# A change to a kernel

A Trainium2 kernel in raw Bass for eight cores. Each change is traced through the code before it is run; then its result is given, and at the end why.

## The reference

~~~python
import jax, jax.numpy as jnp
from jax import lax
import numpy as np
D_MODEL = 2048
BATCH = 8
SEQ = 2048
DEPTH = 4
HEAD_DIM = 128
DIL_GROUPS = ((128, 1), (512, 4), (2048, 16))
HEADS_PER_GROUP = 4
N_ATTN_HEADS = HEADS_PER_GROUP * len(DIL_GROUPS)
ATTN_WIDTH = N_ATTN_HEADS * HEAD_DIM
ATTN_OUT_WIDTH = HEADS_PER_GROUP * HEAD_DIM
BAND_BLOCK = 64
NEG_INF = -1e30
CONV_WIDTH = D_MODEL // 2
CONV_KERNEL = 31
N_MEM = 256
X_HEADS = 4
X_HEAD_DIM = D_MODEL // X_HEADS
D_FF = -(-8 * D_MODEL // (3 * 256)) * 256
IN_WIDTH = 2 * CONV_WIDTH + 3 * ATTN_WIDTH + 2 * D_MODEL
EPS = 1e-6
kernel_name = "hybrid_conformer_dilated_encoder"
def rms_norm(x, g):
    xf = x.astype(jnp.float32)
    y = xf * lax.rsqrt(jnp.mean(xf * xf, axis=-1, keepdims=True) + EPS)
    return (y * g.astype(jnp.float32)).astype(x.dtype)
def layer_norm(x, g, b):
    xf = x.astype(jnp.float32)
    mu = jnp.mean(xf, axis=-1, keepdims=True)
    var = jnp.mean(jnp.square(xf - mu), axis=-1, keepdims=True)
    y = (xf - mu) * lax.rsqrt(var + EPS)
    return (y * g.astype(jnp.float32) + b.astype(jnp.float32)).astype(x.dtype)
def alibi_slopes(n):
    return jnp.exp2(-8.0 * (jnp.arange(n, dtype=jnp.float32) + 1.0) / n)
def conformer_conv_branch(u, w_dw, b_dw, ln_g, ln_b):
    a, gate = jnp.split(u, 2, axis=-1)
    h = a * jax.nn.sigmoid(gate)
    pad = CONV_KERNEL // 2
    h = lax.conv_general_dilated(
        h, w_dw[:, None, :].astype(h.dtype), window_strides=(1,), padding=[(pad, pad)],
        dimension_numbers=("NWC", "WIO", "NWC"), feature_group_count=h.shape[-1]) + b_dw
    h = layer_norm(h, ln_g, ln_b)
    return jax.nn.silu(h)
def dilated_window_attention(q, k, v, window, dilation, slopes):
    B, S, H, Dh = q.shape
    half = window // (2 * dilation)
    L = S // dilation
    nb = -(-L // BAND_BLOCK)
    Lp = nb * BAND_BLOCK
    def to_sub(t):
        return t.reshape(B, L, dilation, H, Dh).transpose(0, 2, 3, 1, 4).astype(jnp.float32)
    qs = jnp.pad(to_sub(q), ((0, 0), (0, 0), (0, 0), (0, Lp - L), (0, 0)))
    kv_pad = ((0, 0), (0, 0), (0, 0), (BAND_BLOCK, Lp - L + BAND_BLOCK), (0, 0))
    kp = jnp.pad(to_sub(k), kv_pad)
    vp = jnp.pad(to_sub(v), kv_pad)
    qb = qs.reshape(B, dilation, H, nb, BAND_BLOCK, Dh)
    def band(t):
        return jnp.concatenate(
            [t[:, :, :, o:o + Lp].reshape(B, dilation, H, nb, BAND_BLOCK, Dh)
             for o in (0, BAND_BLOCK, 2 * BAND_BLOCK)], axis=4)
    kb = band(kp)
    vb = band(vp)
    jq = jnp.arange(Lp).reshape(nb, BAND_BLOCK)
    jk = (jnp.arange(nb)[:, None] * BAND_BLOCK
          + jnp.arange(3 * BAND_BLOCK)[None, :] - BAND_BLOCK)
    rel = jk[:, None, :] - jq[:, :, None]
    valid = (jnp.abs(rel) <= half) & (jk[:, None, :] >= 0) & (jk[:, None, :] < L)
    dist = (dilation * jnp.abs(rel)).astype(jnp.float32)
    s = jnp.einsum("brhnqd,brhnkd->brhnqk", qb, kb) * (Dh ** -0.5)
    s = s - slopes[:, None, None, None] * dist
    s = jnp.where(valid, s, NEG_INF)
    m = jnp.max(s, axis=-1, keepdims=True)
    p = jnp.exp(s - m)
    den = jnp.sum(p, axis=-1, keepdims=True)
    o = jnp.einsum("brhnqk,brhnkd->brhnqd", p, vb) / den
    lse = (m + jnp.log(den))[..., 0]
    o = o.reshape(B, dilation, H, Lp, Dh)[:, :, :, :L].transpose(0, 3, 1, 2, 4).reshape(B, S, H, Dh)
    lse = lse.reshape(B, dilation, H, Lp)[:, :, :, :L].transpose(0, 3, 1, 2).reshape(B, S, H)
    return o, lse
def dilated_mixture_branch(q, k, v):
    B, S, _ = q.shape
    q = q.reshape(B, S, N_ATTN_HEADS, HEAD_DIM)
    k = k.reshape(B, S, N_ATTN_HEADS, HEAD_DIM)
    v = v.reshape(B, S, N_ATTN_HEADS, HEAD_DIM)
    slopes = alibi_slopes(N_ATTN_HEADS)
    outs, lses = [], []
    for g, (window, dilation) in enumerate(DIL_GROUPS):
        hs = slice(g * HEADS_PER_GROUP, (g + 1) * HEADS_PER_GROUP)
        o, lse = dilated_window_attention(q[:, :, hs], k[:, :, hs], v[:, :, hs],
                                          window, dilation, slopes[hs])
        outs.append(o)
        lses.append(lse)
    alpha = jax.nn.softmax(jnp.stack(lses, axis=0), axis=0)
    y = jnp.sum(alpha[..., None] * jnp.stack(outs, axis=0), axis=0)
    return y.reshape(B, S, ATTN_OUT_WIDTH).astype(v.dtype)
def memory_cross_attention(h, memn, w_cq, w_ck, w_cv, w_co):
    B, S, _ = h.shape
    M = memn.shape[1]
    q = (h @ w_cq).reshape(B, S, X_HEADS, X_HEAD_DIM)
    k = (memn @ w_ck).reshape(B, M, X_HEADS, X_HEAD_DIM)
    v = (memn @ w_cv).reshape(B, M, X_HEADS, X_HEAD_DIM)
    s = jnp.einsum("bshd,bmhd->bhsm", q.astype(jnp.float32), k.astype(jnp.float32)) * (X_HEAD_DIM ** -0.5)
    p = jax.nn.softmax(s, axis=-1)
    o = jnp.einsum("bhsm,bmhd->bshd", p, v.astype(jnp.float32)).astype(h.dtype)
    return o.reshape(B, S, D_MODEL) @ w_co
def swiglu_ffn(h, w_gate, w_up, w_down):
    return (jax.nn.silu(h @ w_gate) * (h @ w_up)) @ w_down
def setup_inputs(seed: int = 0) -> dict:
    key = jax.random.key(seed)
    ks = jax.random.split(key, 24)
    f32 = jnp.float32
    def w(k, shape, fan_in):
        return jax.random.normal(k, shape, f32) * (fan_in ** -0.5)
    def gain(k, shape):
        return 1.0 + 0.02 * jax.random.normal(k, shape, f32)
    def bias(k, shape):
        return 0.02 * jax.random.normal(k, shape, f32)
    L = DEPTH
    return {
        "x": jax.random.normal(ks[0], (BATCH, SEQ, D_MODEL), f32),
        "mem": jax.random.normal(ks[1], (BATCH, N_MEM, D_MODEL), f32),
        "w_in": w(ks[2], (L, D_MODEL, IN_WIDTH), D_MODEL),
        "w_dw": w(ks[3], (L, CONV_KERNEL, CONV_WIDTH), CONV_KERNEL),
        "b_dw": bias(ks[4], (L, CONV_WIDTH)),
        "conv_ln_g": gain(ks[5], (L, CONV_WIDTH)),
        "conv_ln_b": bias(ks[6], (L, CONV_WIDTH)),
        "w_conv_out": w(ks[7], (L, CONV_WIDTH, D_MODEL), CONV_WIDTH),
        "w_attn_proj": w(ks[8], (L, ATTN_OUT_WIDTH, D_MODEL), ATTN_OUT_WIDTH),
        "w_o": w(ks[9], (L, D_MODEL, D_MODEL), D_MODEL),
        "g_mix_pre": gain(ks[10], (L, D_MODEL)),
        "g_mix_post": gain(ks[11], (L, D_MODEL)),
        "g_mem": gain(ks[12], (L, D_MODEL)),
        "w_cq": w(ks[13], (L, D_MODEL, D_MODEL), D_MODEL),
        "w_ck": w(ks[14], (L, D_MODEL, D_MODEL), D_MODEL),
        "w_cv": w(ks[15], (L, D_MODEL, D_MODEL), D_MODEL),
        "w_co": w(ks[16], (L, D_MODEL, D_MODEL), D_MODEL),
        "g_x_pre": gain(ks[17], (L, D_MODEL)),
        "g_x_post": gain(ks[18], (L, D_MODEL)),
        "w_ffn_gate": w(ks[19], (L, D_MODEL, D_FF), D_MODEL),
        "w_ffn_up": w(ks[20], (L, D_MODEL, D_FF), D_MODEL),
        "w_ffn_down": w(ks[21], (L, D_FF, D_MODEL), D_FF),
        "g_ffn_pre": gain(ks[22], (L, D_MODEL)),
        "g_ffn_post": gain(ks[23], (L, D_MODEL)),
    }
def reference(x, mem, w_in, w_dw, b_dw, conv_ln_g, conv_ln_b, w_conv_out, w_attn_proj, w_o,
              g_mix_pre, g_mix_post, g_mem, w_cq, w_ck, w_cv, w_co, g_x_pre, g_x_post,
              w_ffn_gate, w_ffn_up, w_ffn_down, g_ffn_pre, g_ffn_post):
    c0 = 2 * CONV_WIDTH
    c1 = c0 + ATTN_WIDTH
    c2 = c1 + ATTN_WIDTH
    c3 = c2 + ATTN_WIDTH
    c4 = c3 + D_MODEL
    for l in range(DEPTH):
        h = rms_norm(x, g_mix_pre[l])
        z = h @ w_in[l]
        u_conv, q, k, v, ga, gb = jnp.split(z, [c0, c1, c2, c3, c4], axis=-1)
        y_conv = conformer_conv_branch(u_conv, w_dw[l], b_dw[l], conv_ln_g[l], conv_ln_b[l]) @ w_conv_out[l]
        y_attn = dilated_mixture_branch(q, k, v) @ w_attn_proj[l]
        merged = jax.nn.sigmoid(ga) * y_conv + jax.nn.sigmoid(gb) * y_attn
        x = x + rms_norm(merged @ w_o[l], g_mix_post[l])
        h = rms_norm(x, g_x_pre[l])
        memn = rms_norm(mem, g_mem[l])
        x = x + rms_norm(memory_cross_attention(h, memn, w_cq[l], w_ck[l], w_cv[l], w_co[l]), g_x_post[l])
        h = rms_norm(x, g_ffn_pre[l])
        x = x + rms_norm(swiglu_ffn(h, w_ffn_gate[l], w_ffn_up[l], w_ffn_down[l]), g_ffn_post[l])
    return x
~~~

## The kernel

This version passes the check below. Parts that the changes do not touch are left out, as marked.

~~~python
import contextlib
import numpy as np
import concourse.bass as bass
import concourse.mybir as mybir
from concourse.bass_utils import run_bass_kernel_spmd
F32 = mybir.dt.float32
BF16 = mybir.dt.bfloat16
AF = mybir.ActivationFunctionType
ALU = mybir.AluOpType
D = 2048
SEQ = 2048
NMEM = 256
# ... lines 13 to 20 left out
class Op:
    __slots__ = ("eng", "fn", "deps", "signal", "val", "is_dma", "sem", "epoch", "extra_wait", "end")
    def __init__(self, eng, fn, is_dma, epoch):
        self.eng = eng
        self.fn = fn
        self.deps = []
        self.signal = is_dma
        self.val = None
        self.is_dma = is_dma
        self.sem = None
        self.epoch = epoch
        self.extra_wait = None
class Sched:
    def __init__(self):
        self.ops = {e: [] for e in ENGS}
        self.last_w = {}
        self.readers = {}
        self.epoch = 0
        self.free = {e: 0.0 for e in ENGS}
        self.dma_free = 0.0
# ... lines 41 to 54 left out
    def time(self, o, dma, us):
# ... lines 56 to 59 left out
        if dma:
# ... lines 61 to 68 left out
    def op(self, eng, fn, reads=(), writes=(), dma=False, us=1.1):
        o = Op(eng, fn, dma, self.epoch)
        deps = {}
        for r in reads:
            w = self.last_w.get(r)
            if w is not None:
                deps[id(w)] = w
        for r in writes:
            w = self.last_w.get(r)
            if w is not None:
                deps[id(w)] = w
            for rd in self.readers.get(r, ()):
                deps[id(rd)] = rd
        for d in deps.values():
            if d is o:
                continue
            if d.eng == "pe" and eng == "pe" and not d.is_dma and not dma:
                continue
            d.signal = True
            o.deps.append(d)
        self.time(o, dma, us)
        for r in writes:
            self.last_w[r] = o
            self.readers[r] = []
        for r in reads:
            self.readers.setdefault(r, []).append(o)
        self.ops[eng].append(o)
        return o
# ... lines 97 to 119 left out
                    o.sem = esem[(e, o.epoch)]
        block = stack.enter_context(nc.Block())
        def replay(e):
            def body(eng):
                seen = {}
                for o in self.ops[e]:
                    waits = []
                    if o.extra_wait is not None:
                        waits.append(o.extra_wait)
                    for d in o.deps:
                        waits.append((d.sem, d.val))
                    for (s, v) in waits:
                        key = id(s)
                        if seen.get(key, 0) >= v:
                            continue
                        seen[key] = v
                        eng.wait_ge(s, v)
                    inst = o.fn(eng)
                    if o.signal:
                        inst.then_inc(o.sem, 16 if o.is_dma else 1)
            return body
        block.tensor(replay("pe"))
        block.scalar(replay("act"))
        block.vector(replay("dve"))
        block.gpsimd(replay("pool"))
        block.sync(replay("sp"))
KB = 1024
NTU = 128
NT = SEQ // NTU
NSLOT = 5
LOOK = 40.0
HA_OFF = 0
RING_OFF = 64 * KB
R0 = RING_OFF + NSLOT * 4 * KB
R_KB = 121
ARENA_BYTES = R0 + R_KB * KB
MM = 0.216
def mask_index(hd, o):
    g = hd // 4
    if g < 2:
# ... lines 160 to 168 stand in the diff
        self.slot = None
class Item:
    __slots__ = ("run", "us", "pieces", "fence")
    def __init__(self, run, us, pieces, fence):
        self.run = run
        self.us = us
        self.pieces = pieces
        self.fence = fence
def O(eng, fn, reads=(), writes=(), dma=False, us=1.1):
    return (eng, fn, reads, writes, dma, us)
class Chain:
    def __init__(self, stages, tag, gates=None):
        self.stages = stages
        self.pos = 0
        self.gates = dict(gates or {})
        self.tag = tag
    def done(self):
        return self.pos >= len(self.stages)
class Background:
    def __init__(self, S):
        self.S = S
        self.chains = []
        self.look = {"act": 3.0, "dve": 3.0, "pool": 3.0, "sp": 2.0, "pe": 0.0}
        self.back = {"act": 4.0, "dve": 5.0, "pool": 6.0, "sp": 4.0, "pe": 0.0}
    def add(self, chain):
        self.chains.append(chain)
        return chain
    def gate(self, c):
        g = c.gates.get(c.pos)
        if g is None:
            return None
        if not g.done():
            return g
        del c.gates[c.pos]
        return None
    def ready(self, c):
        o = c.stages[c.pos][0]
        return self.S.ready(o[2], o[3])
    def issue(self, c):
        for o in c.stages[c.pos]:
# ... lines 209 to 223 left out
    def need(self, tags):
        while True:
            left = [c for c in self.chains if c.tag in tags and not c.done()]
            if not left:
                break
            best = None
            for c in left:
                g = self.gate(c)
                while g is not None:
                    c = g
                    g = self.gate(c)
                r = self.ready(c)
                if best is None or r < best[0]:
                    best = (r, c)
            self.issue(best[1])
        self.chains = [c for c in self.chains if not c.done()]
def build_program(depth=DEPTH):
    nc = bass.Bass("TRN2", target_bir_lowering=False)
    L = depth
    def dram(name, shape, kind, dt=F32):
        return nc.dram_tensor(name, list(shape), dt, kind=kind).ap()
    xT_in = dram("xT", [NT, 128, 16 * NTU], "ExternalInput")
    memT_in = dram("memT", [D, NMEM], "ExternalInput")
    w_in_t = dram("w_in", [L * 84, 128, 16, 128], "ExternalInput")
    w_co_t = dram("w_conv_out", [L * 16, 128, 8, 128], "ExternalInput")
    w_ap_t = dram("w_attn_proj", [L * 16, 128, 4, 128], "ExternalInput")
    w_o_t = dram("w_o", [L * 16, 128, 16, 128], "ExternalInput")
    w_cq_t = dram("w_cq", [L * 16, 128, 16, 128], "ExternalInput")
    w_ck_t = dram("w_ck", [L * 16, 128, 16, 128], "ExternalInput")
    w_cv_t = dram("w_cv", [L * 16, 128, 16, 128], "ExternalInput")
    w_cx_t = dram("w_co", [L * 16, 128, 4, 512], "ExternalInput")
    w_fg_t = dram("w_ffn_gate", [L * 44, 128, 16, 128], "ExternalInput")
    w_fu_t = dram("w_ffn_up", [L * 44, 128, 16, 128], "ExternalInput")
    w_fd_t = dram("w_ffn_down", [L * 16, 128, 44, 128], "ExternalInput")
    NTAP = 8 * NSH * PH
    w_dw_t = dram("w_dw", [L * 8, 128, NTAP + 8], "ExternalInput")
    vecs_in = dram("vecs", [128, L * NV], "ExternalInput")
    mask_in = dram("masks", [128, 29 * 128 + 16], "ExternalInput")
    outT = dram("outT", [NT, 128, 16 * NTU], "ExternalOutput")
    xs = dram("xs_scratch", [NT, 128, 16 * NTU], "Internal")
# ... lines 264 to 269 stand in the diff
    st = contextlib.ExitStack()
    with st:
        arena = st.enter_context(nc.sbuf_tensor("arena", [128, ARENA_BYTES // 2], BF16))
        VEC = st.enter_context(nc.sbuf_tensor("vec", [128, L * NV], F32))
        ONES = st.enter_context(nc.sbuf_tensor("ones", [128, 128], BF16))
        M16 = st.enter_context(nc.sbuf_tensor("m16", [128, 16], BF16))
        IDN = st.enter_context(nc.sbuf_tensor("idn", [128, 128], BF16))
        XST = st.enter_context(nc.sbuf_tensor("xst", [128, 16], F32))
        EPST = st.enter_context(nc.sbuf_tensor("epst", [128, 1], F32))
        PS = st.enter_context(nc.psum_tensor("ps", [128, 4096], F32))
        def banks(b, n, off=0):
            return PS[:, b * 512 + off: b * 512 + off + n]
        def pk(*bs):
            return [("ps", b) for b in bs]
        def keys(off, nbytes):
            return [("A", k) for k in range(off // 512, (off + nbytes - 1) // 512 + 1)]
        def av(off, nbytes, dt=BF16):
            assert off + nbytes <= ARENA_BYTES, (off, nbytes)
            v = arena[:, off // 2: (off + nbytes) // 2]
            if dt == F32:
                v = v.bitcast(F32)
            return v, keys(off, nbytes)
        def rv(off_kb, kb, dt=BF16):
            assert off_kb + kb <= R_KB, (off_kb, kb)
            return av(R0 + int(off_kb * KB), int(kb * KB), dt)
        def rk(off_kb, kb):
            return keys(R0 + int(off_kb * KB), int(kb * KB))
        HA = arena[:, 0: 32768].rearrange("p (c n) -> p c n", c=16)
        def ha_keys(t0=0, t1=SEQ):
            return [("HA", k) for k in range(t0 // NTU, (t1 - 1) // NTU + 1)]
        S.op("sp", lambda e: e.dma_start(out=VEC[:], in_=vecs_in), writes=["vec"], dma=True)
        S.op("dve", lambda e: e.memset(ONES[:], 1.0), writes=["ones"])
        S.op("dve", lambda e: e.memset(EPST[:], EPS), writes=["eps"])
        S.op("pool", lambda e: e.dma_start(out=M16[:], in_=mask_in[:, 28 * 128:28 * 128 + 16]), writes=["m16"], dma=True)
        S.op("pool", lambda e: e.dma_start(out=IDN[:], in_=mask_in[:, 28 * 128 + 16:29 * 128 + 16]), writes=["idn"], dma=True)
        def vec(l, idx, c):
            o = l * NV + idx * 16 + c
            return VEC[:, o:o + 1]
        def cvec(l, idx, cc):
            o = l * NV + 112 + idx * 8 + cc
            return VEC[:, o:o + 1]
        G_MIX_PRE, G_MIX_POST, G_MEM, G_X_PRE, G_X_POST, G_FFN_PRE, G_FFN_POST = range(7)
        BG = Background(S)
        items = []
        def add(run, us=0.0, pieces=(), fence=False):
# ... lines 315 to 321 left out
        def root(ra, src, reads, keys, scale, us):
            return [O("act", lambda e: e.activation(out=ra, in_=src, func=AF.Ln, scale=scale, bias=EPST[:]),
                      reads + ["eps"], keys, us=us + 0.6),
                    O("act", lambda e: e.activation(out=ra, in_=ra, func=AF.Exp, scale=-0.5), keys, keys, us=us)]
        def y_stat(tag, ry):
# ... lines 327 to 333 left out
            return BG.add(Chain([[O("pe", mm, abk + ["ones"], pbs, us=0.5)] + root(ra, banks(6, 1024), pbs, rkk, 1.0 / D, 1.1)], tag))
        def tile_chain(tag, t, buf, yr, l, g_pre, x_src, x_dst, prev, stat, final=False, gain="pool", slot=0, pre=False):
# ... lines 336 to 363 left out
            if not final:
                rxa, rxk = RX[slot]
                ssp = banks(7, NTU, slot % 4 * NTU)
# ... lines 367 to 389 left out
            return BG.add(Chain(stages, tag, gates))
        def ubuf(a_kb, b_kb=None):
            return rv(a_kb, 8, F32), rv(a_kb + 8 if b_kb is None else b_kb, 8, F32)
        def tags(name, t0, t1):
            return {(name, t) for t in range(t0, t1)}
        def evac_y(l, g_post, yi, m, t0, n, b0, ysb, sqb):
# ... lines 396 to 398 left out
            src = banks(b0, n)
# ... lines 400 to 402 left out
            S.op("act", lambda e: e.activation(out=YS[:, 0:n], in_=src, func=AF.Copy, scale=vec(l, g_post, m)),
# ... lines 404 to 406 left out
            if m == 0:
                S.op("act", lambda e: e.activation(out=acc, in_=src, func=AF.Square), reads=pk(*nb), writes=acck)
            else:
                S.op("act", lambda e: e.activation(out=SQ[:, 0:n], in_=src, func=AF.Square), reads=pk(*nb), writes=sqk)
            S.op("act", lambda e: e.dma_start(out=ys[yi][tl:tl + nt, :, m * NTU:(m + 1) * NTU].rearrange("t p n -> p t n"),
                                              in_=YS[:, 0:n].rearrange("p (t n) -> p t n", t=nt)),
                 reads=ysk, writes=[("ys", yi, m, t) for t in range(tl, tl + nt)], dma=True, us=1.8)
            if 0 < m < 15:
                S.op("pool", lambda e: e.tensor_tensor(out=acc, in0=acc, in1=SQ[:, 0:n], op=ALU.add), reads=acck + sqk, writes=acck, us=2.4)
            elif m == 15:
                BG.need({"s1", "s2", "s3"})
# ... lines 418 to 423 left out
        def half_mm(p, rhs_fn, rkeys, kcn, b0, k0=0, ktot=None):
            ktot = kcn if ktot is None else ktot
            wv = p.view
            for q0 in range(0, kcn, 8):
                q1 = min(q0 + 8, kcn)
# ... lines 429 to 434 left out
                S.op("pe", mm, reads=p.keys + rkeys, writes=pk(b0, b0 + 1), us=2 * (q1 - q0) * MM)
                if q1 < kcn:
                    BG.step()
# ... lines 438 to 445 left out
        AO3 = [rv(32 + 8 * i, 8)[0].rearrange("p (c n) -> p c n", c=4) for i in range(2)]
        AOF = rv(32, 16)[0].rearrange("p (h c n) -> p h c n", h=2, c=4)
        MEMN, mn_k = rv(113, 8)
        MEMN3 = MEMN.rearrange("p (c n) -> p c n", c=16)
        KXV, kxv_k = rv(105, 8)
        KXV3 = KXV.rearrange("p (c n) -> p c n", c=16)
        KVST = [rv(101, 2), rv(103, 2)]
        MASK, mask_k = rv(94, 7)
        def mem_norm(l, after):
            MEMF, mf_k = rv(82, 8, F32)
            MSQ, ms_k = rv(90, 4)
            RM, rm_k = rv(94, 0.5, F32)
            M3 = MEMF.rearrange("p (c n) -> p c n", c=16)
            Q3 = MSQ.rearrange("p (c n) -> p c n", c=16)
            prev = after
            for q in range(2):
                qs = slice(q * 128, (q + 1) * 128)
                def ss(e):
                    for c in range(16):
                        i = e.matmul(banks(6, 128), lhsT=ONES[:], rhs=Q3[:, c, :], start=(c == 0), stop=(c == 15))
                    return i
                def mk(h, qs=qs):
                    def f(e):
                        for c in range(8 * h, 8 * h + 8):
                            i = e.scalar_tensor_tensor(out=MEMN3[:, c, qs], in0=M3[:, c, :], scalar=vec(l, G_MEM, c), in1=RM,
                                                       op0=ALU.mult, op1=ALU.mult)
                        return i
                    return [O("dve", f, mf_k + rm_k + ["vec"], mn_k, us=2.9)]
                prev = BG.add(Chain([
                    [O("sp", lambda e, qs=qs: e.dma_start(out=M3, in_=memT_in.rearrange("(c p) n -> p c n", p=128)[:, :, qs]),
                       (), mf_k, True, 4.0)],
                    [O("act", lambda e: e.activation(out=MSQ, in_=MEMF, func=AF.Square), mf_k, ms_k, us=2.0)],
                    [O("pe", ss, ms_k + ["ones"], pk(6), us=0.95)] + root(RM, banks(6, 128), pk(6), rm_k, 1.0 / D, 0.4), mk(0), mk(1)],
                    ("mem", l), {0: prev} if prev is not None else {}))
        def glu_stage(l):
            SIG = [rv(48 + 2 * i, 2) for i in range(2)]
            UST = [rv(52 + 2 * i, 2) for i in range(2)]
            CU = [rv(56 + 4.5 * i, 4.5) for i in range(2)]
            DG = [rv(65 + 5 * i, 5) for i in range(2)]
            CO = [rv(75 + 2 * i, 2) for i in range(2)]
# ... lines 486 to 493 stand in the diff
                us, usk = UST[par]
                def run_g():
                    b0 = next_pair()
                    half_mm(gp, ha_rhs(hf), half_ha(hf), 16, b0)
                    S.op("act", lambda e: e.activation(out=sg, in_=banks(b0, 1024), func=AF.Sigmoid), reads=pk(b0, b0 + 1), writes=sgk)
                def run_a():
                    b1 = next_pair()
                    half_mm(ap_, ha_rhs(hf), half_ha(hf), 16, b1)
                    S.op("dve", lambda e: e.tensor_tensor(
                        out=us.rearrange("p (q a) -> p q a", q=PH), in0=banks(b1, 1024).rearrange("p (a q) -> p q a", q=PH),
                        in1=sg.rearrange("p (a q) -> p q a", q=PH), op=ALU.mult), reads=pk(b1, b1 + 1) + sgk, writes=usk)
                    S.op("sp", lambda e: e.dma_start(out=ud[cc][:, :, hf * 128:(hf + 1) * 128], in_=us.rearrange("p (q a) -> p q a", q=PH)),
                         reads=usk, writes=[("ud", cc, hf)], dma=True)
                add(run_g, 32 * MM, (gp,))
                add(run_a, 32 * MM, (ap_,))
            co_ctr = [0]
            def cu3(cc):
                return CU[cc % 2][0][:, 0:8 * 260].rearrange("p (g a) -> p g a", g=8)
            def conv_load(cc):
                u3, uk = cu3(cc), CU[cc % 2][1]
                w, wk = WT[cc % 2]
                S.op("sp", lambda e: e.dma_start(out=w[:, 0:NTAP + 8], in_=w_dw_t[l * 8 + cc]), writes=wk, dma=True, us=0.7)
                S.op("dve", lambda e: e.memset(u3[:, :, 0:2], 0.0), writes=uk, us=0.1)
                S.op("dve", lambda e: e.memset(u3[:, :, 258:260], 0.0), writes=uk, us=0.1)
                for p in range(PH):
                    S.op("sp", lambda e, p=p: e.dma_start(out=u3[16 * p:16 * (p + 1), :, 2:258],
                                                          in_=ud[cc].rearrange("(g c) q a -> q c g a", c=16)[p]),
                         reads=[("ud", cc, 0), ("ud", cc, 1)] + uk, writes=[("CU", cc % 2, p)], dma=True, us=0.25)
            def conv_taps(cc):
                w, wk = WT[cc % 2]
                nv = 4 * NSH * PH
                for h4 in range(2):
                    dg, dgk = DG[h4]
                    S.op("dve", lambda e, dg=dg, h4=h4: e.tensor_tensor(
                        out=dg.rearrange("p (v c) -> p v c", c=16), in0=M16[:].unsqueeze(1).broadcast_to([128, nv, 16]),
                        in1=w[:, h4 * nv:(h4 + 1) * nv].unsqueeze(2).broadcast_to([128, nv, 16]), op=ALU.mult),
                        reads=["m16"] + wk, writes=dgk, us=2.9)
            def conv_run(cc, h4):
                u3 = cu3(cc)
                ukk = CU[cc % 2][1] + [("CU", cc % 2, p) for p in range(PH)]
# ... lines 534 to 536 left out
                def cmm(e):
                    d4 = dg.rearrange("p (g s m) -> p g s m", g=4, s=NSH)
                    for g in range(4):
                        for s in range(NSH):
                            i = e.matmul(banks(b0, 256, g * 256), lhsT=d4[:, g, s, :],
                                         rhs=u3[:, h4 * 4 + g, s:s + 256], start=(s == 0), stop=(s == NSH - 1))
# ... lines 543 to 550 left out
                for q in range(PH):
                    S.op("sp", lambda e, q=q: e.dma_start(
                        out=cd[cc].rearrange("(g c) q b -> q c g b", c=16)[q][:, 4 * h4:4 * h4 + 4, :],
                        in_=co[16 * q:16 * (q + 1), :].rearrange("p (g b) -> p g b", g=4)),
                        reads=cok, writes=[("cd", cc, h4, q)], dma=True, us=0.15)
# ... lines 556 to 562 left out
            def conv_back(cc):
                for hh in range(2):
                    S.op("sp", lambda e, hh=hh: e.dma_start(
                        out=SC3[hh][:, cc, :], in_=cd[cc][:, 4 * hh:4 * hh + 4, :].rearrange("p q b -> p (q b)")),
                        reads=[("cd", cc, h4, q) for h4 in range(2) for q in range(PH)], writes=sc_keys(hh, cc, cc + 1), dma=True)
            for cc in range(8):
                glu(cc, 0)
            add(lambda: (BG.need(tags("u3", 8, 16) | tags("u0", 8, 16)), mem_norm(l, None)))
# ... lines 571 to 579 left out
        def ln_chains(l):
# ... lines 581 to 612 left out
            prev = BG.add(Chain(stages, ("ln", l)))
            MEAN4 = MEAN.rearrange("p (h q b) -> p h q b", h=2, q=4)
            RSTD4 = RSTD.rearrange("p (h q b) -> p h q b", h=2, q=4)
            for cc in range(8):
# ... lines 617 to 630 left out
                prev = BG.add(Chain([st_[0][0], st_[0][1], st_[1][0], st_[1][1], st_[2][0], st_[2][1]], ("ln", l), {0: prev}))
        def kv_items(l):
            out = []
            pw = {}
            def k_item(m, wt):
                p = Piece(wt[l * 16 + m])
                def f():
                    def mm(e):
                        for kc in range(16):
                            i = e.matmul(banks(7, 256), lhsT=p.view[:, kc, :], rhs=MEMN3[:, kc, :], start=(kc == 0), stop=(kc == 15))
                        return i
                    S.op("pe", mm, reads=p.keys + mn_k, writes=pk(7), us=1.8)
                    S.op("act", lambda e: e.activation(out=KXV3[:, m, :], in_=banks(7, 256), func=AF.Copy), reads=pk(7), writes=kxv_k, us=0.4)
                out.append((f, 8.5 * MM, (p,)))
            def wk_item(c, hp):
                if hp == 0:
                    pw["w"] = Piece(w_cq_t[l * 16 + c], 2)
                p = pw["w"]
                sb, sbk = KVST[c % 2]
                def f():
                    def mm(e):
                        for h in range(2):
                            for dc in range(4):
                                i = e.matmul(banks(7, 256, h * 256), lhsT=p.view[:, 4 * (2 * hp + h) + dc, :],
                                             rhs=KXV3[:, 4 * (2 * hp + h) + dc, :], start=(dc == 0), stop=(dc == 3))
                        return i
                    S.op("pe", mm, reads=p.keys + kxv_k, writes=pk(7), us=0.9)
                    S.op("act", lambda e: e.activation(out=sb[:, hp * 512:(hp + 1) * 512], in_=banks(7, 512), func=AF.Copy,
                                                       scale=vec(l, G_X_PRE, c)), reads=pk(7) + ["vec"], writes=sbk, us=0.7)
                    if hp == 1:
                        S.op("act", lambda e: e.dma_start(out=wk_d[c], in_=sb), reads=sbk, writes=[("wk", c)], dma=True, us=0.8)
                out.append((f, 4.3 * MM, (p,)))
            def vw_item(h, n4, mt):
                if mt == 0:
                    pw["w"] = Piece(w_cx_t[l * 16 + h * 4 + n4], 2)
                p = pw["w"]
                sb, sbk = KVST[n4 % 2]
                def f():
                    def mm(e):
                        for dc in range(4):
                            i = e.matmul(banks(7, 512), lhsT=KXV3[:, 4 * h + dc, mt * 128:(mt + 1) * 128], rhs=p.view[:, dc, :],
                                         start=(dc == 0), stop=(dc == 3))
                        return i
                    S.op("pe", mm, reads=p.keys + kxv_k, writes=pk(7), us=0.9)
                    S.op("act", lambda e: e.activation(out=sb[:, mt * 512:(mt + 1) * 512], in_=banks(7, 512), func=AF.Copy),
                         reads=pk(7), writes=sbk, us=0.65)
                    if mt == 1:
                        S.op("act", lambda e: e.dma_start(out=vw_d[2 * h:2 * h + 2, :, n4 * 512:(n4 + 1) * 512].rearrange("t p n -> p t n"),
                                                          in_=sb.rearrange("p (t n) -> p t n", t=2)),
                             reads=sbk, writes=[("vw", h, n4)], dma=True, us=0.9)
# ... lines 681 to 693 left out
        def attention(l, conv_tail):
# ... lines 695 to 705 left out
            def proj_items(n):
# ... lines 707 to 712 left out
                for (chunk, (dstT, dk)) in ((16 + hd, QT[par]), (28 + hd, KT[par])):
                    p = Piece(w_in_t[l * 84 + chunk], 2)
# ... lines 715 to 730 left out
                pv_ = Piece(w_in_t[l * 84 + 40 + hd], 4)
                for tq in range(4):
                    def itv(tq=tq):
                        def vmm(e):
                            for tl in range(4):
# ... lines 736 to 738 left out
                                for kc in range(16):
                                    i = e.matmul(banks(7, 128, tl * 128),
                                                 lhsT=HA[:, kc, start: start + 127 * d + 1: d],
                                                 rhs=pv_.view[:, kc, :], start=(kc == 0), stop=(kc == 15))
                            return i
                        S.op("pe", vmm, reads=pv_.keys + hk_all, writes=pk(7), us=3.8)
# ... lines 745 to 756 left out
            def attn_items(n):
# ... lines 758 to 767 left out
                for c in range(4):
# ... lines 769 to 798 left out
                    def pv_item(c=c, st_=st_):
# ... lines 800 to 804 left out
                        def pvmm(e):
# ... lines 806 to 813 left out
                            os_ = list(rng_o.keys())
# ... lines 815 to 824 left out
                        if g == 0:
                            BG.need({("ad", c)})
# ... lines 827 to 844 left out
                        if g == 2 and c == 3:
                            for q in range(4):
                                sl = slice(512 * q, 512 * (q + 1))
                                ak, dk_ = acco_k[4 * q:4 * q + 4], accd_k[4 * q:4 * q + 4]
                                BG.add(Chain([
# ... lines 850 to 855 left out
            add(lambda: BG.need({("mem", l)}))
            add(lambda: S.op("pool", lambda e: e.dma_start(out=MASK, in_=mask_in[:, 0:28 * 128]), writes=mask_k, dma=True))
# ... lines 858 to 881 left out
            for n in range(12):
                A = attn_items(n)
                P = proj_items(n + 1) if n + 1 < 12 else []
                for c in range(4):
# ... lines 886 to 895 left out
                    if n == 2 and c == 3:
                        add(lambda: BG.need({("ln", l)}))
# ... lines 898 to 903 left out
            add(lambda: BG.need({("ad", q) for q in range(4)}))
# ... lines 905 to 908 left out
        def gates(l, hf):
            (SGA, sgak), (SGB, sgbk) = SGX
            def proj(src, rhs_fn, rkeys, kcn, after):
                p = Piece(src)
                def run():
                    b = next_pair()
                    half_mm(p, rhs_fn, rkeys, kcn, b)
                    after(b)
                add(run, 2 * kcn * MM, (p,))
            for m in range(16):
                proj(w_in_t[l * 84 + 52 + m], ha_rhs(hf), half_ha(hf), 16, lambda b: S.op(
# ... lines 920 to 923 left out
                proj(w_in_t[l * 84 + 68 + m], ha_rhs(hf), half_ha(hf), 16, lambda b: S.op(
# ... lines 925 to 933 left out
        def out_proj(l, wt, kcn, rhs_fn, rkeys_fn, hf, g_post, yi, ysb, at=None):
            for m in range(16):
                st_ = {}
                parts = [(k0, min(16, kcn - k0)) for k0 in range(0, kcn, 16)]
                for i, (k0, kn) in enumerate(parts):
                    p = Piece(wt[l * 16 + m][:, k0:k0 + kn, :])
                    def run(p=p, k0=k0, kn=kn, i=i, m=m, st_=st_):
                        if i == 0:
                            st_["b"] = next_pair()
                        half_mm(p, rhs_fn, rkeys_fn(k0, kn), kn, st_["b"], k0, kcn)
# ... lines 944 to 947 left out
                if at is not None and m in at:
                    add(at[m])
# ... lines 950 to 958 left out
        def load_wk():
            for q in range(4):
                S.op("sp", lambda e, q=q: e.dma_start(out=X_WK3[:, 4 * q:4 * q + 4, :], in_=wk_d[4 * q:4 * q + 4].rearrange("c p n -> p c n")),
                     reads=[("wk", c) for c in range(4 * q, 4 * q + 4)], writes=rk(8 * q, 8), dma=True, us=3.1)
        X_VB = [ubuf(48), ubuf(64)]
        def load_vw(qs, gates):
            stages = [[O("sp", lambda e, q=q: e.dma_start(out=X_VW3[:, 2 * q:2 * q + 2, :], in_=vw_d[2 * q:2 * q + 2].rearrange("c p n -> p c n")),
                         [("vw", q, n4) for n4 in range(4)], rk(48 + 8 * q, 8), True, 3.1)] for q in qs]
            BG.add(Chain(stages, "vw", gates))
        def cross_half(l, hf, s_end=None, y_at=None):
            SCL = float(512 ** -0.5)
            def s_run(t):
# ... lines 971 to 973 left out
                for q in range(2):
# ... lines 975 to 981 left out
                    if q == 0:
                        if t > 0:
                            n_run(t - 1)
                        BG.step()
# ... lines 986 to 1031 left out
            for t in range(8):
                add(lambda t=t: (BG.need({("u1", 8 * hf + t)}), s_run(t)), 32 * MM)
# ... lines 1034 to 1038 left out
            add(lambda: (BG.need({"vw"}), n_run(7)))
# ... lines 1040 to 1049 left out
        def ffn_up(l, hf, at=None, late=None):
            pieces = [(Piece(w_fg_t[l * 44 + f], 2 if late and f < 2 else 1), Piece(w_fu_t[l * 44 + f], 2 if late and f < 1 else 1))
                      for f in range(44)]
            bk = {}
            def block(p, i, tt):
                if tt == 0:
                    bk[i] = next_pair()
                t0 = hf * 1024 + tt * 512
                for q in range(2):
                    def mm(e, q=q):
                        for kc in range(8 * q, 8 * q + 8):
                            r = e.matmul(banks(bk[i] + tt, 512), lhsT=p.view[:, kc, :], rhs=HA[:, kc, t0:t0 + 512],
                                         start=(kc == 0), stop=(kc == 15))
                        return r
                    S.op("pe", mm, reads=p.keys + ha_keys(t0, t0 + 512), writes=pk(bk[i] + tt), us=8 * MM)
                    if q == 0:
                        BG.step()
            def silu(b, f):
                sg, sgk = F_SG[f % 2]
                S.op("act", lambda e: e.activation(out=sg, in_=banks(b, 1024), func=AF.Silu), reads=pk(b, b + 1), writes=sgk)
            def prod(b, f):
                sg, sgk = F_SG[f % 2]
                S.op("dve", lambda e: e.tensor_tensor(out=ACTH3[:, f, :], in0=banks(b, 1024), in1=sg, op=ALU.mult),
                     reads=pk(b, b + 1) + sgk, writes=rk(2 * f, 2), us=1.3)
            def full(p, f, after):
                def run():
                    b = next_pair()
                    half_mm(p, ha_rhs(hf), half_ha(hf), 16, b)
                    after(b, f)
                add(run, 32 * MM, (p,))
            f0 = 0
            if late is not None:
                first = [(pieces[0][0], 0, silu, 0), (pieces[0][1], 1, prod, 0), (pieces[1][0], 2, silu, 1)]
                for p, i, after, f in first:
                    add(lambda p=p, i=i: block(p, i, 0), 16 * MM, (p,))
                add(late)
                for p, i, after, f in first:
                    add(lambda p=p, i=i, after=after, f=f: (block(p, i, 1), after(bk[i], f)), 16 * MM, (p,))
                full(pieces[1][1], 1, prod)
                f0 = 2
            for f in range(f0, 44):
                if at is not None and f in at:
                    add(at[f])
                full(pieces[f][0], f, silu)
                full(pieces[f][1], f, prod)
# ... lines 1095 to 1100 left out
        def start():
            pv = [None] * 5
            for t, b in zip(range(NT), (0, 1, 2, 3, 4, 0, 1, 2, 0, 1, 2, 0, 1, 2, 0, 1)):
                pv[b] = tile_chain(("u0", t), t, (G_UB + F_UB)[b], (), 0, G_MIX_PRE, xT_in, None, pv[b], None, gain=("pool", "dve")[t % 2], slot=b)
            BG.need(tags("u0", 0, 8))
        add(start)
        for l in range(L):
            last = l == L - 1
# ... lines 1109 to 1115 left out
            def u1a(l=l, xin=xin):
                s = y_stat("s1", RYa)
                pv = None
                for t in range(8):
                    pv = tile_chain(("u1", t), t, ubuf(0), [(0, RYa)], l, G_X_PRE, xin, (xs, "xs"), pv, s, gain=None, slot=3, pre=True)
            add(u1a)
            gates(l, 1)
            out_proj(l, w_o_t, 16, lambda kc, tt: MERG3[:, kc, tt * 512:(tt + 1) * 512], lambda k0, kn: rk(48, 32), 1, G_MIX_POST, 0, M_YSB,
                     at={6: lambda: (BG.need(tags("u1", 0, 8)), load_wk())})
            pst = {}
            def u1b(l=l, xin=xin, pst=pst):
                blocked.update(range(NSLOT))
                s = y_stat("s1", RYb)
                pv = [None] * 4
                for t, b in zip(range(8, 16), (0, 1, 2, 0, 1, 0, 1, 0)):
                    pv[b] = tile_chain(("u1", t), t, (X_UB + X_VB)[b], [(0, RYb)], l, G_X_PRE, xin, None, pv[b], s, gain=None, slot=b)
                load_vw([2, 3, 0, 1], {2: pv[2]})
                pst["x"] = pv
            add(u1b, fence=True)
            def u2a(l=l, pst=pst):
                s = y_stat("s2", RYa)
                pst["w"] = [Chain([[]], "gate"), Chain([[]], "gate")]
                pv = {0: pst["x"][0], 1: pst["x"][1], 2: pst["w"][0], 3: pst["w"][1]}
                for t, b in zip(range(8), (0, 1, 2, 3, 0, 2, 3, 0)):
                    pv[b] = tile_chain(("u2", t), t, (X_UB + X_WB)[b], [(1, RYa)], l, G_FFN_PRE, xs, None, pv[b], s, slot=b)
            def wk_done(pst=pst):
                for c in pst["w"]:
                    c.pos = 1
            def ring_back():
                BG.need({("u2", 1)})
                blocked.difference_update(range(4))
            cross_half(l, 0)
            add(u2a)
            cross_half(l, 1, s_end=wk_done, y_at={6: ring_back})
            add(lambda: (blocked.clear(), BG.need(tags("u2", 0, 4))))
            def u2b(l=l, xin=xin):
                s = y_stat("s2", RYc)
                pv = [None] * 2
                for t in range(8, 16):
                    pv[t % 2] = tile_chain(("u2", t), t, F_UB[t % 2], [(0, RYb), (1, RYc)], l, G_FFN_PRE, xin, (xs, "xs"), pv[t % 2], s, slot=4 + t % 2, pre=True)
            ffn_up(l, 0, at={28: lambda: BG.need(tags("u2", 8, 16))}, late=lambda u2b=u2b: (BG.need(tags("u2", 4, 8)), u2b()))
            ffn_down(l, 0)
            dst = (outT, "out") if last else (xs, "xs")
            def u3(hf, bufs, yr, l=l, last=last, dst=dst):
                s = y_stat("s3", yr[-1][1])
                pv = [None] * len(bufs)
                for t in range(8 * hf, 8 * hf + 8):
# ... lines 1163 to 1169 stand in the diff
                    for t in range(8, 16):
                        S.op("sp", lambda e, t=t: e.dma_start(out=XH[t - 8], in_=xs[t]), reads=[("xs", t)], writes=[("XH", t)], dma=True, us=3.1)
                add(x_early)
            ffn_down(l, 1)
            if not last:
                add(lambda u3=u3: u3(1, G_UB, [(2, RYa)]))
        def end():
            s = y_stat("s3", RYa)
            for t in range(8, 16):
                tile_chain(("u3", t), t, ((XH[t - 8], [("XH", t)]), rv(8 * (t - 8), 8, F32)), [(2, RYa)], L - 1, G_MIX_PRE, None,
                           (outT, "out"), None, s, final=True)
        add(end)
        add(lambda: BG.need(tags("u3", 8, 16)))
        slots = [None] * NSLOT
        ring = [av(RING_OFF + s_ * 4 * KB, 4 * KB) for s_ in range(NSLOT)]
        order = []
        for i, x in enumerate(items):
            for p in x.pieces:
                if p not in order[-8:]:
                    if not any(q is p for q in order[-40:]):
                        order.append(p)
        first_use = {}
        for i, x in enumerate(items):
            for p in x.pieces:
                first_use.setdefault(id(p), i)
        fences = [i for i, x in enumerate(items) if x.fence] + [len(items)]
        nextp = [0]
        def load(p, s_):
            v, k = ring[s_]
            kcn, w = p.src.shape[1], p.src.shape[2]
            p.view = v[:, 0:kcn * w].rearrange("p (k c) -> p k c", k=kcn)
# ... lines 1201 to 1207 stand in the diff
            while nextp[0] < len(order):
                p = order[nextp[0]]
                fu = first_use[id(p)]
                if (fu > fence and fence != len(items)) or (fu > i and cum[fu] - cum[i] > LOOK):
                    break
                free = [(rr[0] + k) % NSLOT for k in range(NSLOT)]
                free = [s_ for s_ in free if s_ not in blocked and (slots[s_] is None or slots[s_].uses == 0)]
                if not free:
                    break
                load(p, free[0])
                rr[0] = free[0] + 1
                nextp[0] += 1
        cum = [0.0]
        for x in items:
            cum.append(cum[-1] + x.us)
        for i, x in enumerate(items):
            prefetch(i)
            for p in x.pieces:
                assert p.slot is not None, i
            x.run()
            for p in x.pieces:
                p.uses -= 1
            BG.step()
        S.op("sp", lambda e: e.nop(), reads=[("out", t) for t in range(NT)])
        S.emit(nc, st)
    return nc
def _tile_w(w):
    Lw, K, N = w.shape
    t = w.reshape(Lw, K // 128, 128, N // 128, 128).transpose(0, 3, 2, 1, 4)
    return np.ascontiguousarray(t).reshape(Lw * (N // 128), 128, K // 128, 128)
def _alibi_masks():
    slopes = np.exp2(-8.0 * (np.arange(12, dtype=np.float64) + 1.0) / 12)
    kk = np.arange(128)[:, None]
    qq = np.arange(128)[None, :]
    out = np.zeros((128, 29 * 128 + 16), np.float32)
    out[:, 28 * 128 + 16:] = np.eye(128, dtype=np.float32)
    out[:, 28 * 128:28 * 128 + 16] = (np.arange(128)[:, None] % 16 == np.arange(16)[None, :]).astype(np.float32)
    dil = (1, 4, 16)
    for hd in range(12):
        g = hd // 4
# ... lines 1248 to 1277 left out
def kernel(**inputs):
    L = DEPTH
# ... lines 1280 to 1306 left out
    res = run_bass_kernel_spmd(_NC_CACHE["nc"], in_maps, core_ids=list(range(8)))
# ... lines 1308 to 1310 left out
~~~

## The check

Each version is built for the chip and then run in the instruction-level simulator with its race detector on. The run must end, and the outputs must be finite and agree with the reference within bounds. A version can fail by a data race, a semaphore race, a deadlock, NaN or inf, wrong values, a read of memory that it has not written, or a refusal by the build. The simulator fills memory that was never written with NaN and refuses most reads of bytes that still belong to an earlier tile. The race detector takes semaphore waits and drains, with what follows from them, as order. Queue order serves between TensorE's matmuls and transposes, except in the row-tile case below; on another engine it does not order a compute instruction's write after an earlier compute instruction's read, whatever the distance. It also counts as data races, when nothing orders them, two engines on one PSUM bank and 32-partition quadrant, reads included; two matmuls from different row tiles of one tiling mode into one bank and quadrant; and two Pool instructions in which different Q7 cores both read or both write the same 16 partitions, the cores being counted from each operand's start partition. A wait on an engine's compute instruction covers its earlier compute instructions. Most reads of SBUF or PSUM bytes last written under another tensor's name are refused, padding included.

## Change 1, to the kernel above

~~~diff
--- before.py
+++ after.py
@@ -160,9 +160,11 @@
         return hd * 3 + (o + 1)
     return 24 + (hd - 8)
 class Piece:
-    __slots__ = ("src", "uses", "view", "keys", "slot")
-    def __init__(self, src, uses=1):
+    __slots__ = ("src", "uses", "view", "keys", "slot", "reads", "us")
+    def __init__(self, src, uses=1, reads=(), us=3.1):
         self.src = src
+        self.reads = list(reads)
+        self.us = us
         self.uses = uses
         self.view = None
         self.keys = None
@@ -264,6 +266,7 @@
     ys = [dram(f"ys{i}_scratch", [NT, 128, 16 * NTU], "Internal") for i in range(3)]
     wk_d = dram("wk_scratch", [16, 128, 1024], "Internal", BF16)
     vw_d = dram("vw_scratch", [8, 128, 2048], "Internal", BF16)
+    wb = dram("wb_scratch", [16, 128, 16, 128], "Internal", BF16)
     ud = dram("u_scratch", [8, 128, PH, 256], "Internal", BF16)
     cd = dram("c_scratch", [8, 128, PH, 256], "Internal", BF16)
     S = Sched()
@@ -486,8 +489,7 @@
             WT = [rv(79 + 1.5 * i, 1.5, F32) for i in range(2)]
             ctr = [0]
             def glu(cc, hf):
-                gp = Piece(w_in_t[l * 84 + 8 + cc])
-                ap_ = Piece(w_in_t[l * 84 + cc])
+                gp, ap_ = [Piece(w_in_t[l * 84 + i]) if l == 0 else Piece(wb[i], 1, [("wb", i)], 1.7) for i in (8 + cc, cc)]
                 par = ctr[0] % 2
                 ctr[0] += 1
                 sg, sgk = SIG[par]
@@ -1163,7 +1165,13 @@
                     b = t % len(bufs)
                     pv[b] = tile_chain(("u3", t), t, bufs[b], yr, min(l + 1, L - 1), G_MIX_PRE, xs, dst, pv[b], s, final=last, slot=(4 if hf == 0 else 0) + b, pre=hf == 0)
             add(lambda u3=u3: u3(0, F_UB, [(1, RYa), (2, RYc)]))
-            ffn_up(l, 1, at={28: lambda: BG.need(tags("u3", 0, 8))})
+            def copy_w(i, l=l):
+                S.op("pool", lambda e: e.dma_start(out=wb[i], in_=w_in_t[(l + 1) * 84 + i]), writes=[("wb", i)], dma=True, us=3.1)
+            at = {28: lambda: BG.need(tags("u3", 0, 8))}
+            if not last:
+                at.update({29 + k: lambda k=k, copy_w=copy_w: copy_w(8 + k // 2 if k % 2 == 0 else k // 2) for k in range(15)})
+                at[28] = lambda copy_w=copy_w: (BG.need(tags("u3", 0, 8)), copy_w(15))
+            ffn_up(l, 1, at=at)
             if last:
                 def x_early():
                     S.op("sp", lambda e: e.nop(), writes=ha_keys(), us=0.1)
@@ -1201,7 +1209,7 @@
             p.keys = k[0:kcn * w * 2 // 512]
             p.slot = s_
             slots[s_] = p
-            S.op("pool", lambda e: e.dma_start(out=p.view, in_=p.src), writes=k, dma=True, us=3.1 * kcn * w / 2048)
+            S.op("pool", lambda e: e.dma_start(out=p.view, in_=p.src), reads=p.reads, writes=k, dma=True, us=p.us * kcn * w / 2048)
         rr = [0]
         def prefetch(i):
             fence = next(f for f in fences if f >= i)
~~~

### Trace

1. The hunks in order:
 - `Piece` gains `reads` and `us`, defaults `()` and 3.1.
 - A new Internal DRAM tensor `wb`, shape [16, 128, 16, 128], BF16, 8 MiB.
 - `glu(cc, hf)` takes its pieces from `w_in_t[l * 84 + i]` for l == 0 and otherwise from `wb[i]`, reads `("wb", i)`, for i in (8 + cc, cc).
 - `copy_w(i)` is a pool DMA from `w_in_t[(l + 1) * 84 + i]` (F32) to `wb[i]` (BF16). It is hung on `ffn_up(l, 1)` through `at`, at keys 28 to 43, when not last.
 - `load` passes `reads=p.reads` and scales the time by `p.us`. No PSUM bank or SBUF byte range is added.

2. Piece defaults. Old call sites such as `Piece(w_cq_t[l * 16 + c], 2)` keep `uses` as second positional argument. The new call `Piece(wb[i], 1, [("wb", i)], 1.7)` gives src, uses 1, reads and us in that order. `__slots__` lists both new names, so the assignments are legal. For old pieces `reads` is an empty list and `us` is 3.1, so `3.1 * kcn * w / 2048` is unchanged. Closed by the constructor signature.

3. Shapes at the load. `wb[i]` is [128, 16, 128], so `kcn, w = p.src.shape[1], p.src.shape[2]` gives 16 and 128. The view is 2048 BF16 elements, 4096 bytes, one ring slot of `4 * KB`. The order of the pair is (8 + cc, cc), so gp gets the gate chunk and ap_ the value chunk, as in the removed lines. Closed.

4. Legality of the copy. Source F32, destination BF16: a cast. The Trainium skill's DMA page puts a cast during DMA on GpSimd only, and `S.op("pool", ...)` is that queue. The contiguous last dim has 128 elements and each destination element is named once. The load from `wb` is BF16 to BF16, also on pool, which needs no cast. The source index is at most (L-1)*84 + 15, inside L*84, since `if not last` limits l to L-2. Closed.

5. Could a load be traced before its copy, so that `last_w.get(("wb", i))` is missing? Prefetch stops when `cum[fu] - cum[i] > LOOK`, 40 us. Between the last `at` item of `ffn_up(l, 1)` and the first glu of layer l+1 stands `ffn_down(l, 1)`. With `w_fd_t` of 44 K-chunks and 16 m values, `2 * kcn * MM` per m is 88 * 0.216, about 19 us, about 304 us in all. The first glu piece cannot be loaded until well into that stretch, after all the copies have been traced. Where a copy exists, the load therefore finds its writer and gets a wait on its DMA semaphore. The semaphore assignment itself is in left-out lines; `replay` shows `waits.append((d.sem, d.val))` and a DMA increment of 16.

6. Could the copy in layer l+1 overwrite `wb[i]` while layer l+1 loads still read it? Each load is entered through `self.readers.setdefault(r, []).append(o)` under ("wb", i). The later `copy_w` takes every reader as a dependency by `for rd in self.readers.get(r, ())`. The two loads of a chunk, for hf 0 and hf 1, both stand in that list. Closed for read-then-write. Write-then-write closes by `last_w` in the same loop.

7. Do the copies run at all? `ffn_up(l, 1, at=at)` passes late=None, so `f0 = 0` and the loop `for f in range(f0, 44)` visits 28 to 43; each `if at is not None and f in at: add(at[f])` adds the item. The lambdas bind `k=k` and `copy_w=copy_w`, and `copy_w` binds `l=l`, so deferred running does not pick up a later l. The override `at[28]` keeps `BG.need(tags("u3", 0, 8))`. Closed.

8. Which chunks are copied? The expression `8 + k // 2 if k % 2 == 0 else k // 2` parses as (8 + k // 2) for even k and k // 2 for odd k, with `for k in range(15)`:
 - k=0 at f=29: 8. k=1: 0. k=2: 9. k=3: 1.
 - k=6: 11. k=7: 3.
 - k=12: 14. k=13 at f=42: 6. k=14 at f=43: 15.
 Even k covers 8 to 15, eight chunks. Odd k, being 1, 3, 5, 7, 9, 11, 13, covers 0 to 6, seven chunks. k=15, which would give 7, is not in range(15).

9. Does the sixteenth copy supply the missing one? At 28 it is `copy_w(15)`. Chunk 15 was already made by k=14. The total is 16 copies but 15 distinct indices: 15 twice, 7 never. Is there another writer of `wb`? The key ("wb", i) is written only in `copy_w`, and `wb` is Internal, so no input fills it.

10. Is chunk 7 read? `for cc in range(8): glu(cc, 0)` reaches cc = 7, where the pair is i = 15 and i = 7. For l = 1 the second piece is `Piece(wb[7], 1, [("wb", 7)], 1.7)`. At its load `last_w.get(("wb", 7))` is None, so there is no wait, and the DMA brings 128 x 4096 bytes of never-written DRAM into a ring slot. There is no race, since no writer exists.

11. Where do the bytes go? Never-written memory holds NaN. If the load goes through, `half_mm(ap_, ...)` in `run_a` uses them as the stationary operand, so every output of that chunk in `banks(b1, 1024)` would be NaN. The vector multiply by `sg` would store NaN in `us`, and a DMA would put it in `ud[7]`. The convolution of channels 896 to 1023 would then carry it. The layer norm over all 1024 conv channels would spread it to every channel of every token of layer 1, and the output with it. The first visible symptom is NaN. The read of unwritten memory is its cause, but the DMA itself is not a read of another tensor's bytes, so it would not be refused on that ground.

12. Remaining place: the two copies of chunk 15. The second, at f=43, waits for the first through `last_w`, and both carry the same data. Harmless. The pool queue gets 16 further DMAs, each waiting only on earlier-traced work, so no cycle forms.

13. Weighing. Dependencies, shapes, dtype and timing of the copies all close. The index set does not: `wb[7]` has no writer and is read in every layer after the first, on every schedule. The forecast is NaN during layer 1. The nearest alternative is a report of the same fault as a read of unwritten memory.

Verdict before the run: it produces NaN or inf (chance of passing: 2 in 100).

### Result

The version produced NaN or inf.

~~~text
NonfiniteError: wb_scratch has 262144 nan elements, 100%
~~~

## Trying a fix

Steps 8 to 11 found this fault. The 262144 NaN elements of `wb_scratch` are 128 * 16 * 128, exactly one chunk, which fits the unwritten `wb[7]`. The line `at[28]` must copy 7; `range(16)` would place 7 at key 44, which `range(f0, 44)` never visits.

~~~diff
--- before.py
+++ after.py
@@ -1171,5 +1171,5 @@
             if not last:
                 at.update({29 + k: lambda k=k, copy_w=copy_w: copy_w(8 + k // 2 if k % 2 == 0 else k // 2) for k in range(15)})
-                at[28] = lambda copy_w=copy_w: (BG.need(tags("u3", 0, 8)), copy_w(15))
+                at[28] = lambda copy_w=copy_w: (BG.need(tags("u3", 0, 8)), copy_w(7))
             ffn_up(l, 1, at=at)
             if last:
~~~

Key 28 now copies chunk 7, and keys 29 to 43 copy 8 to 15 and 0 to 6, so each of the 16 chunks is written once per layer before its loads. The count of DMAs stays the same. What the NaN stop may have hidden is the later layers: rewriting `wb` after its readers, and the semaphore assignment in left-out lines. The reader list in `S.op` covers the first, so a pass is likely. Chance of passing: 92 in 100.

The patched version passed the check.

The pass bears out that the missing copy of chunk 7 was the fault, and the patched version was not run on a chip. The patch cures it: the sixteen DMAs now write sixteen different chunks, the loads of chunk 7 find a writer to wait for, and the redundant second copy of chunk 15 goes. Of the change nothing is given up. Mending the index expression over `range(15)` and leaving key 28 alone would have served too. The order of the copies and loads rests partly on left-out lines, which the run tested only as a whole.

## Why change 1 failed

The deciding rule comes from the code: `wb` is Internal and filled only by `copy_w`, so each chunk that `glu` reads needs a copy of its own. For a key that is read, `S.op` adds a wait only where `last_w` holds a writer. Before the change each of these loads read its chunk from `w_in_t`, an input that is whole. A chip would be harmed too, since the value weights of chunk 7 would be whatever that DRAM held. That is not run.

The trace in hindsight. The forecast was right. Step 8 decided it by listing the indices, and steps 9 and 10 tied the missing one to its read. The failing run was stopped at `wb_scratch`, so the spread through convolution and layer norm in step 11 was not shown. Step 5 rested on the left-out body of `ffn_down`, and step 6 on the left-out calls for the second half. The patched version passes with the same loads and with its copies issued at the same places, which supports both without testing either alone.

To carry over. When a change moves data through a new scratch tensor whose chunks are written one by one from an index expression, list the written indices and compare them with the read indices as sets; the number of copies can match while one chunk is written twice and another not at all.
